# A change to a kernel

A Trainium2 kernel in Tile. Each change is traced through the code before it is run; then its result is given, and at the end why.

## The inputs

From the reference program:

~~~python
D_MODEL = 2048
BATCH = 1
SEQ = 256
DEPTH = 1
DN_HEAD_DIM = 128
DN_HEADS = (D_MODEL // 2) // DN_HEAD_DIM
DN_WIDTH = DN_HEADS * DN_HEAD_DIM
CONV_WIDTH = 4
CHUNK = 64
POOL_WINDOWS = (2, 4, 8, 16)
POOL_GROUPS = len(POOL_WINDOWS)
POOL_WIDTH = D_MODEL - DN_WIDTH
POOL_GROUP_DIM = POOL_WIDTH // POOL_GROUPS
MIX_WIDTH = DN_WIDTH + POOL_WIDTH
IN_COLS = 4 * DN_WIDTH + 2 * DN_HEADS + POOL_WIDTH
N_EXPERTS = 16
N_GROUPS = 4
EXPERTS_PER_GROUP = N_EXPERTS // N_GROUPS
TOP_K = 2
D_EXPERT = 1024
DISPATCH_BLOCK = 128
PLE_DIM = 256
ALPHA = (2.0 * DEPTH) ** 0.25
BETA_INIT = (8.0 * DEPTH) ** -0.25
LN_EPS = 1e-5
RMS_EPS = 1e-6
kernel_name = "hybrid_deltanet_pool_groupmoe_deepnorm"
_drawn_inputs = setup_inputs
def setup_inputs(seed: int = 0) -> dict:
    key = jax.random.key(seed)
    ks = jax.random.split(key, 24)
    f32 = jnp.float32
    nrm = lambda k, shape: jax.random.normal(k, shape, f32)
    dt = jnp.exp(jax.random.uniform(ks[5], (DEPTH, DN_HEADS), f32, math.log(1e-3), math.log(1e-1)))
    return {
        "x": nrm(ks[0], (BATCH, SEQ, D_MODEL)),
        "p": nrm(ks[1], (DEPTH, BATCH, SEQ, PLE_DIM)),
        "w_in": nrm(ks[2], (DEPTH, D_MODEL, IN_COLS)) * D_MODEL ** -0.5,
        "conv_w": nrm(ks[3], (DEPTH, CONV_WIDTH, 3 * DN_WIDTH)) * CONV_WIDTH ** -0.5,
        "a_log": jnp.log(jax.random.uniform(ks[4], (DEPTH, DN_HEADS), f32, 1.0, 16.0)),
        "dt_bias": dt + jnp.log(-jnp.expm1(-dt)),
        "dn_norm_w": 1.0 + 0.02 * nrm(ks[6], (DEPTH, DN_HEAD_DIM)),
        "pool_w": nrm(ks[7], (DEPTH, POOL_GROUPS, POOL_GROUP_DIM, POOL_GROUP_DIM)) * POOL_GROUP_DIM ** -0.5,
        "pool_scale": 1.0 + 0.1 * nrm(ks[8], (DEPTH, POOL_WIDTH)),
        "w_out": nrm(ks[9], (DEPTH, MIX_WIDTH, D_MODEL)) * (MIX_WIDTH ** -0.5 * BETA_INIT),
        "ln1_g": 1.0 + 0.02 * nrm(ks[10], (DEPTH, D_MODEL)),
        "ln1_b": 0.02 * nrm(ks[11], (DEPTH, D_MODEL)),
        "w_router": nrm(ks[12], (D_MODEL, N_EXPERTS)) * D_MODEL ** -0.5,
        "b_router": 0.01 * nrm(ks[13], (N_EXPERTS,)),
        "w_e_gate": nrm(ks[14], (DEPTH, N_EXPERTS, D_MODEL, D_EXPERT)) * D_MODEL ** -0.5,
        "w_e_up": nrm(ks[15], (DEPTH, N_EXPERTS, D_MODEL, D_EXPERT)) * D_MODEL ** -0.5,
        "w_e_down": nrm(ks[16], (DEPTH, N_EXPERTS, D_EXPERT, D_MODEL)) * (D_EXPERT ** -0.5 * BETA_INIT),
        "ln2_g": 1.0 + 0.02 * nrm(ks[17], (DEPTH, D_MODEL)),
        "ln2_b": 0.02 * nrm(ks[18], (DEPTH, D_MODEL)),
        "w_ple_proj": nrm(ks[19], (DEPTH, PLE_DIM, D_MODEL)) * (PLE_DIM ** -0.5 * BETA_INIT),
        "w_ple_gate": nrm(ks[20], (DEPTH, D_MODEL, D_MODEL)) * D_MODEL ** -0.5,
    }
def setup_inputs(seed=0):
    import zlib
    import numpy as np
    out = dict(_drawn_inputs(seed))
    spreads = {}
    factors = {'dn_norm_w': 3.555, 'ln2_g': 2.948, 'ln2_b': 2.963}
    for name, (base, spread) in spreads.items():
        noise = np.random.default_rng([zlib.crc32(name.encode()), seed]).standard_normal(out[name].shape)
        drawn = base * np.exp(spread * noise) if base else spread * noise
        out[name] = __import__('jax').numpy.asarray(drawn.astype(out[name].dtype))
    for name, factor in factors.items():
        out[name] = (out[name] * factor).astype(out[name].dtype)
    return out
~~~

## The kernel

This version passes the check below. Parts that the changes do not touch are left out, as marked.

~~~python
import math
from collections import deque
from itertools import chain
from contextlib import ExitStack
import concourse.bass as bass
import concourse.tile as tile
from concourse import mybir
from concourse.bass import ds
F32 = mybir.dt.float32
F32R = mybir.dt.float32r
I32 = mybir.dt.int32
AF = mybir.ActivationFunctionType
# ... lines 13 to 15 left out
D = 2048
S = 256
NB = S // 128
NE = 16
DE = 1024
PLE = 256
SL = 64
FAR = 4096.0
KC = D // 128
# ... lines 25 to 31 stand in the diff
DA, DS, DU, DT, DV, DW, DR, DN = (6, 8), (12, 10), (3, 3), (4, 4), (6, 2), (3, 3), (4, 4), (14, 8)
DH = 128
NH = 8
CONV = 4
ALPHA = 2.0 ** 0.25
LN_EPS = 1e-5
RMS_EPS = 1e-6
def trunk(tc, x, p, w_in, conv_w, a_log, dt_bias, dn_norm_w, pool_w, pool_scale, w_out,
          ln1_g, ln1_b, w_router, b_router, w_e_gate, w_e_up, w_e_down, ln2_g, ln2_b,
# ... lines 41 to 43 left out
    with es:
        es.enter_context(tc.manual_schedule())
        const = es.enter_context(tc.tile_pool(name="const", bufs=1, side="left"))
        rawH = es.enter_context(tc.tile_pool(name="rawH", bufs=4, side="left"))
# ... lines 48 to 50 left out
        ident = const.tile([128, 128], F32, name="ident")
# ... lines 52 to 57 left out
        nc.gpsimd.affine_select(ident, ones, pattern=[[-1, 128]], base=0, channel_multiplier=1,
# ... lines 59 to 76 left out
        mhalf = const.tile([128, 1], F32, name="mhalf")
# ... lines 78 to 80 left out
        slot = const.tile([128, SL], F32, name="slot")
        nc.gpsimd.iota(slot, pattern=[[1, SL]], base=0, channel_multiplier=0, allow_small_or_imprecise_dtypes=True)
        tri4 = const.tile([128, 4, 4], F32, name="tri4")
# ... lines 84 to 88 left out
        def rsqrt(dst, src):
# ... lines 90 to 92 left out
            nc.gpsimd.tensor_tensor(dst, src, mhalf.to_broadcast([128, n]), op=ALU.pow)
        hlH = head.enter_context(tc.tile_pool(name="hlH", bufs=8, side="left"))
        ypool = head.enter_context(tc.tile_pool(name="ypool", bufs=1, side="left"))
        yh = ypool.tile([128, KC, S], F32R, name="yh")
        yl = ypool.tile([128, KC, S], F32R, name="yl")
# ... lines 98 to 101 left out
        pp = post.enter_context(tc.tile_pool(name="pp", bufs=4, space=PSUM))
        pd = mix.enter_context(tc.tile_pool(name="pd", bufs=4, space=PSUM))
        xh = dn.tile([128, KC, S], F32R, name="xh")
        xl = dn.tile([128, KC, S], F32R, name="xl")
# ... lines 106 to 113 left out
        xs = [[t1k("x0"), t1k("x1")] for t in range(NB)]
# ... lines 115 to 213 left out
        def delta(hg, st):
# ... lines 215 to 315 left out
            for n, b in enumerate(LEVELS):
# ... lines 317 to 331 left out
                pt = psd("pt").rearrange("p (u c) -> p u c", c=64)
# ... lines 333 to 419 left out
            for hp in range(2):
# ... lines 421 to 426 left out
                yy = y[:, 2 * hp:2 * hp + 2]
# ... lines 428 to 468 left out
        bg = deque([gates()])
        evs, pools = deque(), deque()
        def step():
            for q in (evs, pools, bg):
                while q:
                    try:
                        next(q[0])
                        break
                    except StopIteration:
                        q.popleft()
        def conv(kind, hg, h0, ps):
            hp = (h0, h0 + 1)
            cb = {h: {"q": 0, "k": 8, "v": 16}[kind] + 4 * hg + h for h in hp}
            acc = {h: t256("acc") for h in hp}
# ... lines 483 to 530 left out
                w = rawH.tile([128, 4, 256], F32, name="raw", tag="raw")
# ... lines 532 to 539 left out
        raws = deque([lambda: rawH.tile([128, 2, 512], F32, name="raw", tag="raw")])
        def stream(srcs):
            for s in srcs:
                raws.rotate(1)
                raw = raws[0]()
                nc.sync.dma_start(raw, s.rearrange("(k p) c -> p k c", p=128))
                hi = hlH.tile([128, 2, 512], F32R, name="hi", tag="hl")
                lo = hlH.tile([128, 2, 512], F32R, name="lo", tag="hl")
                for k in range(2):
                    nc.scalar.copy(hi[:, k], raw[:, k])
                    nc.vector.tensor_sub(lo[:, k], raw[:, k], hi[:, k])
                    yield (hi, lo)
        def win_srcs():
            for kind, hg in order:
                c = base[kind] + 512 * hg
                for k in range(0, KC, 2):
                    yield w_in[k * 128:(k + 2) * 128, c:c + 512]
        def wout_srcs():
            for cs, ks in wout_order:
                for c in cs:
                    for k in ks:
                        yield w_out[k * 128:(k + 2) * 128, c * 512:(c + 1) * 512]
        wout_order = [((0, 1), (8, 10, 12, 14, 0, 2)), ((0, 1), (4, 6)), ((2,), range(0, KC, 2)), ((3,), range(0, KC, 2))]
        ws = stream(chain(win_srcs(), wout_srcs()))
        ready = deque()
        for n in range(LOOK):
            xload(n)
            xpose(2 * n)
            for _ in range(2):
                ready.append(next(ws))
        for gidx, (kind, hg) in enumerate(order):
            if kind == "q":
                bg.append(delta(hg, st[hg]))
            banks = [pp.tile([128, 2, 256], F32, name="pp", tag="pp") for _ in range(2)]
            for k0 in range(0, KC, 2):
                if gidx == 0:
                    if LOOK + k0 // 2 < 4:
                        xload(LOOK + k0 // 2)
                    if k0 + 2 * LOOK < KC:
                        xpose(k0 + 2 * LOOK)
                hi, lo = ready[0]
                for bk in range(2):
                    nxt = next(ws, None)
                    if nxt:
                        ready.append(nxt)
                    for h in (2 * bk, 2 * bk + 1):
                        hc = slice(h * 128, (h + 1) * 128)
                        o = banks[bk][:, h % 2]
                        for k in range(2):
                            kk = k0 + k
                            first = kk == 0 and h % 2 == 0
                            last = kk == KC - 1
                            for n, (a, b) in enumerate(((hi, xh), (hi, xl), (lo, xh))):
                                nc.tensor.matmul(o, a[:, k, hc], b[:, kk], start=(first and n == 0), stop=(last and n == 2),
                                                 skip_group_check=True)
                        if h % 2 and k0 == KC - 2:
                            evs.append(evac(kind, hg, h - 1, banks[bk]))
                        step()
                ready.popleft()
                ready.popleft()
            if gidx == 0:
                xs = None
        acc = {}
        def wout(c, ks, first, last):
            if first:
                acc[c] = [pp.tile([128, 512], F32, name="pp", tag="pp") for _ in range(NB)]
            for k0 in ks:
                hi, lo = ready[0]
                for k in range(2):
                    nxt = next(ws, None)
                    if nxt:
                        ready.append(nxt)
                    for t in range(NB):
                        ts_ = slice(t * 128, (t + 1) * 128)
                        for n, (a, b) in enumerate(((yh, hi), (yh, lo), (yl, hi))):
                            nc.tensor.matmul(acc[c][t], a[:, k0 + k, ts_], b[:, k], start=(first and k0 == ks[0] and k == 0 and n == 0),
                                             stop=(last and k0 == ks[-1] and k == 1 and n == 2))
                        step()
                ready.popleft()
                ready.popleft()
        for c in (0, 1):
            wout(c, wout_order[0][1], True, False)
# ... lines 622 to 628 stand in the diff
        spool["raw"] = rawH
# ... lines 630 to 635 stand in the diff
            return hl.tile([128, 1040], dtype, name=name, tag="hl")[:, 0:1024]
        def n16(name):
            return const.tile([128, NB, NE], F32, name=name)
        pm_ = post.enter_context(tc.tile_pool(name="pm", bufs=3, space=PSUM))
        plg = post.enter_context(tc.tile_pool(name="plg", bufs=1, space=PSUM))
        def pm():
            return pm_.tile([128, 512], F32, name="pm", tag="pm")
        rw = hl_tile("rw")
        wr, wg1, wb1 = (rw[:, n * 256:(n + 1) * 256].rearrange("p (k e) -> p k e", e=NE) for n in range(3))
        sums = rw[:, 768:800].rearrange("p (a e) -> p a e", e=NE)
        br = rw[:, 800:816]
        cols = hl_tile("cols")
        nc.scalar.dma_start(wr, w_router.rearrange("(k p) e -> p k e", p=128))
        nc.scalar.dma_start(br, b_router[None, :].to_broadcast([128, NE]))
        for n, v in enumerate((ln1_g, ln1_b, ln2_g, ln2_b)):
            nc.scalar.dma_start(cols[n * KC:(n + 1) * KC, 0:128], v.rearrange("(b c) -> b c", c=128))
        for n, v in enumerate((ln1_g, ln1_b)):
# ... lines 653 to 655 left out
        nc.gpsimd.tensor_tensor(below, le, ident, op=ALU.subtract)
        lncol = const.tile([128, 4, KC], F32, name="lncol")
        ln1p = const.tile([128, 2, 2, 8], F32, name="ln1p")
        gw, bw = (const.tile([128, NE], F32, name=n) for n in ("gw", "bw"))
        def router_weights():
# ... lines 661 to 663 left out
            nc.tensor.transpose(ps[:, 0:64], cols[0:64, 0:128], ident[0:64, 0:64])
            for j in range(2):
                nc.tensor.transpose(ps[:, 64 + j * 16:80 + j * 16], cols[0:16, 640 + j:896:2], ident[0:16, 0:16])
            yield
            nc.vector.tensor_copy(lncol.rearrange("p a k -> p (a k)"), ps[:, 0:64])
            nc.vector.tensor_copy(ln1p.rearrange("p j n q -> p (j n q)"), ps[:, 64:96])
            for n, v in enumerate((wg1, wb1)):
                nc.vector.tensor_tensor(v, wr, lncol[:, n, :, None].to_broadcast([128, KC, NE]), op=ALU.mult)
                nc.vector.tensor_reduce(sums[:, n], v.rearrange("p k e -> p e k"), axis=AX.X, op=ALU.add)
# ... lines 673 to 679 left out
            nc.vector.tensor_tensor(bw, ps[:, 16:32], br, op=ALU.add)
# ... lines 681 to 683 left out
        def rows256(w, row):
            return w[row, :].rearrange("(p j) f -> p j f", j=2)
# ... lines 686 to 689 left out
        todo = deque((("rows", w, e * D + q * 256, j), "whole") for e in range(NE) for w in (wg, wu) for q in range(8) for j in range(2))
        loaded = deque()
        def begin(tag):
            n = min(SLOTS[tag][1], len(todo))
            raw, slot_ = slot_tile(tag), [tag, n]
            new = [todo.popleft() for _ in range(n)]
            srcs = [v for v, _ in new]
            parts = [raw[:, i * 1024:(i + 1) * 1024] for i in range(n)]
            if n == 2 and srcs[0][0] == srcs[1][0] == "rows" and srcs[0][1:3] == srcs[1][1:3]:
                load(rows256(srcs[0][1], slice(srcs[0][2], srcs[0][2] + 256)), raw)
            else:
                for v, part in zip(srcs, parts):
# ... lines 702 to 708 stand in the diff
            cs = slice(c * 512, (c + 1) * 512)
            for t in range(NB):
                nc.vector.scalar_tensor_tensor(x1[:, t, cs], xr[:, t], ALPHA, acc[t], op0=ALU.mult, op1=ALU.add)
            for t in range(NB):
                nc.vector.bn_stats(stats[:, t, c], x1[:, t, cs])
            yield
            xT = hl_tile("xT").rearrange("p (t k c) -> p t k c", t=NB, c=128)
            for t in range(NB):
                ps = pm()
                for j in range(4):
                    d = c * 512 + j * 128
                    nc.tensor.transpose(ps[:, j * 128:(j + 1) * 128], x1[:, t, d:d + 128], ident)
                nc.scalar.copy(xT[:, t].rearrange("p k c -> p (k c)"), ps)
# ... lines 722 to 727 left out
        bg.append(router_weights())
        def run(gen):
            for _ in gen:
                pass
        for cs, ks in wout_order[1:]:
            for c in cs:
                xr = slot_tile("pre").rearrange("p (t c) -> p t c", t=NB)
                nc.sync.dma_start(xr, x[:, c * 512:(c + 1) * 512].rearrange("(t p) c -> p t c", p=128))
                for k0 in ks:
                    wout(c, (k0,), c > 1 and k0 == ks[0], k0 == ks[-1])
                    if (c == 2 and k0 % 4 == 2 or c == 3) and len(loaded) < 2 * RING:
# ... lines 739 to 751 stand in the diff
        def layer_stats(tag):
            mv = const.tile([128, NB, 2], F32, name="mv" + tag)
            rs = const.tile([128, NB], F32, name="rs" + tag)
            for t in range(NB):
                nc.vector.bn_aggr(mv[:, t], stats[:, t])
            nc.vector.tensor_scalar(rs, mv[:, :, 1], LN_EPS, None, op0=ALU.add)
# ... lines 758 to 760 left out
        def busy(n):
            ps = pm()
            for _ in range(n):
                nc.tensor.matmul(ps, ident, rw[:, 0:512], start=True, stop=True)
        busy(B0)
        nmr = const.tile([128, NB], F32, name="nmr")
        nc.vector.scalar_tensor_tensor(nmr, mv[:, :, 0], -1.0, rs, op0=ALU.mult, op1=ALU.mult)
        def standardise(c):
            for t in range(NB):
                v = x1[:, t, c * 512:(c + 1) * 512]
                nc.scalar.activation(v, v, AF.Identity, bias=nmr[:, t:t + 1], scale=rs[:, t:t + 1])
        standardise(0)
        pr, sel, w4, gate, M, posx = (n16(n) for n in ("pr", "sel", "w4", "gate", "M", "posx"))
        c2 = [const.tile([128, NB], F32, name=f"c2{i}") for i in range(3)]
        q4 = [cols[:, n:n + 128].rearrange("p (n i j) -> p n i j", i=4, j=4) for n in (384, 512)]
        g4 = [const.tile([128, 8], F32, name=f"g4{i}") for i in range(2)]
        bc = lambda a, n: a[:, :, None].to_broadcast([128, NB, n])
        for t in range(NB):
            nc.vector.scalar_tensor_tensor(pr[:, t], gw, mv[:, t, 0:1], pL[:, t], op0=ALU.mult, op1=ALU.subtract)
        nc.vector.tensor_scalar(c2[0], rs, -1.0, None, op0=ALU.mult)
        for t in range(NB):
            nc.vector.scalar_tensor_tensor(pr[:, t], pr[:, t], c2[0][:, t:t + 1], bw, op0=ALU.mult, op1=ALU.add)
        nc.vector.tensor_reduce(c2[0], pr, axis=AX.X, op=ALU.max)
        nc.vector.tensor_tensor(pr, pr, bc(c2[0], NE), op=ALU.subtract)
        nc.scalar.activation(pr, pr, AF.Exp)
        for c in range(1, 4):
            standardise(c)
        def ranks(dst, v, n):
            a, b = q4[0][:, 0:n], q4[1][:, 0:n]
            vj = v[:, :, None, :].to_broadcast([128, n, 4, 4])
            vi = v[:, :, :, None].to_broadcast([128, n, 4, 4])
            nc.vector.tensor_tensor(a, vj, vi, op=ALU.is_equal)
            nc.vector.tensor_tensor(b, vj, vi, op=ALU.is_gt)
            nc.vector.tensor_tensor(a, a, tri4[:, None].to_broadcast([128, n, 4, 4]), op=ALU.mult)
            nc.vector.tensor_add(a, a, b)
            nc.vector.tensor_reduce(dst, a, axis=AX.X, op=ALU.add)
        g44 = lambda a: a.rearrange("p t (g i) -> p (t g) i", i=4)
        ranks(g44(sel), g44(pr), 8)
        nc.vector.tensor_scalar(sel, sel, 1.5, None, op0=ALU.is_lt)
        nc.vector.tensor_mul(w4, pr, sel)
        nc.vector.tensor_reduce(g4[0], g44(w4), axis=AX.X, op=ALU.add)
        ranks(g4[1].rearrange("p (t g) -> p t g", g=4), g4[0].rearrange("p (t g) -> p t g", g=4), NB)
        nc.vector.tensor_scalar(g4[1], g4[1], 0.5, None, op0=ALU.is_lt)
        gb = g4[1][:, :, None].to_broadcast([128, 8, 4])
        nc.vector.tensor_tensor(g44(M), g44(sel), gb, op=ALU.mult)
        ps = pm().rearrange("p (a e) -> p a e", e=NE)
        nc.tensor.matmul(ps[:, 0], below, M[:, 0], start=True, stop=True)
        nc.tensor.matmul(ps[:, 1], all1, M[:, 0], start=True, stop=False)
        nc.tensor.matmul(ps[:, 1], below, M[:, 1], start=False, stop=True)
        nc.tensor.matmul(ps[:, 2], all1, M[:, 0], start=True, stop=False)
        nc.tensor.matmul(ps[:, 2], all1, M[:, 1], start=False, stop=True)
# ... lines 812 to 823 stand in the diff
            nc.vector.tensor_mul(w4, pr, M)
            nc.vector.tensor_reduce(c2[0], w4, axis=AX.X, op=ALU.add)
            nc.vector.reciprocal(c2[1], c2[0])
            nc.vector.tensor_tensor(gate, w4, bc(c2[1], NE), op=ALU.mult)
        nbk = const.tile([128, NE], F32, name="nbk")
        cnt = const.tile([128, NE], F32, name="cnt")
        ntot = const.tile([128, 1], F32, name="ntot")
        ntoti = const.tile([128, 1], I32, name="ntoti")
        head.close()
        keep = es.enter_context(tc.tile_pool(name="keep", bufs=1, side="left"))
        r0 = keep.tile([128, NB, D], F32, name="r0")
        evac = es.enter_context(tc.tile_pool(name="evac", bufs=6, side="right"))
        def keep_tile(name, dtype=F32):
            return keep.tile([128, 1040], dtype, name=name, tag="X", bufs=4)
        def x_tiles():
            return [keep_tile("X")[:, 0:1024].rearrange("p (k s) -> p k s", s=128) for _ in range(2)]
# ... lines 840 to 845 stand in the diff
            eng.tensor_tensor(lo, raw, hi, op=ALU.subtract)
            return hi, lo
        def onehot(q):
            P = keep.tile([128, NB, 2, SL], F32, name="P", tag="P", bufs=2)
            for t in range(NB):
                nc.vector.tensor_tensor(P[:, t], slot[:, None, :].to_broadcast([128, 2, SL]),
                                        posx[:, t, 2 * q:2 * q + 2, None].to_broadcast([128, 2, SL]), op=ALU.is_equal)
            return P
        P0 = onehot(0)
# ... lines 855 to 857 left out
        psum = es.enter_context(tc.tile_pool(name="psum", bufs=4, space=PSUM))
        def pa():
            return psum.tile([128, 512], F32, name="pa", tag="pa")
        def pt():
            return psum.tile([128, 512], F32, name="pt", tag="pt")
# ... lines 863 to 869 stand in the diff
                for t in range(NB):
                    for a, v in enumerate(HALVES):
                        nc.tensor.matmul(ps[v], P[:, t, a], x1[:, t, c * 512:(c + 1) * 512], start=(t == 0), stop=(t == NB - 1))
                return ps
            def pairs(c, ps):
                v = xg[c // 2][:, c % 2 * 512:(c % 2 + 1) * 512].rearrange("p (q j r) -> p q j r", q=2, j=2)
                (nc.vector.tensor_copy if c % 2 else nc.scalar.copy)(v, ps.rearrange("p (q r j) -> p q j r", q=2, j=2))
            def turned(c):
                ps = pt()
                for i in range(4):
                    d = c % 2 * 512 + i * 128
                    nc.tensor.transpose(ps[:, i * 128:(i + 1) * 128], xg[c // 2][:, d:d + 128], ident)
                return ps
# ... lines 883 to 897 stand in the diff
            for c in range(1, 4):
                was = pick(c)
                yield
                pairs(c, was)
                now = turned(c - 1)
                yield
                put(c - 1, now)
                was = now = None
            yield
            now = turned(3)
            yield
            put(3, now)
        def gu_evac(acc, raws, tile=evac_tile):
            raw = tile()
            yield
            nc.scalar.copy(raw, acc)
            yield
            yield
            raws.append(raw)
        def hs_tile():
            if len(HS) % 2 == 0:
                pair.append(slot_tile(hs_tag(len(HS) // 2)))
            return pair[-1][:, len(HS) % 2 * 512:(len(HS) % 2 + 1) * 512]
        def hs_tag(pr):
            return "raw" if pr < 4 else "pre"
        HS, pair = [], []
        def hidden(raws, out, tile=hs_tile, temp=evac_tile):
            tr = []
            yield
            for raw in raws:
                ps = pt()
                for f in range(4):
                    nc.tensor.transpose(ps[:, f * 128:(f + 1) * 128], raw[:, f * 128:(f + 1) * 128], ident)
# ... lines 931 to 934 left out
            nc.scalar.activation(h, tr[0], AF.Tanh, scale=0.5)
            yield
            yield
            nc.vector.scalar_tensor_tensor(h, h, 1.0, tr[0], op0=ALU.add, op1=ALU.mult)
            hs = tile()
            nc.vector.tensor_mul(hs, h, tr[1])
            yield
            yield
            yield
            out.append(hs.rearrange("p (f a s) -> p a f s", a=2, s=SL))
        def gu_matmuls(acc, X, kk, w):
# ... lines 946 to 961 stand in the diff
        s1 = [const.tile([128, NB], F32, name=f"s1{i}") for i in range(4)]
        ei = const.tile([128, 1], I32, name="ei")
        gv = const.tile([128, 1], F32, name="gv")
# ... lines 965 to 971 stand in the diff
                nc.gpsimd.affine_select(tri[:, 0], tri[:, 0], pattern=[[1, NE], [-1, NE]], base=0, channel_multiplier=0,
                                        compare_op=ALU.is_gt, fill=0.0)
                nc.vector.tensor_tensor(tri[:, 1], nbk[:, None, :].to_broadcast([128, NE, NE]), tri[:, 0], op=ALU.mult)
                first, ind, v16, own = sm
                sum_(first, tri[:, 1])
                nc.vector.tensor_add(v16, first, nbk)
                nc.vector.tensor_scalar(ind, first, icnt, None, op0=ALU.is_le)
                nc.vector.tensor_scalar(v16, v16, icnt, None, op0=ALU.is_gt)
                nc.vector.tensor_mul(ind, ind, v16)
                nc.vector.tensor_mul(v16, ind, slot[:, 0:NE])
                sum_(s1[0][:, 0:1], v16)
                nc.vector.tensor_copy(ei, s1[0][:, 0:1])
                nc.vector.tensor_mul(v16, ind, first)
                sum_(s1[0][:, 0:1], v16)
                nc.vector.tensor_sub(s1[1][:, 0:1], icnt, s1[0][:, 0:1])
                nc.vector.tensor_scalar(s1[1][:, 0:1], s1[1][:, 0:1], float(SL), float(SL), op0=ALU.mult, op1=ALU.add)
# ... lines 988 to 993 left out
                Pv = misc[:, 512:512 + NB * SL].rearrange("p (t s) -> p t s", s=SL)
                for t in range(NB):
                    nc.vector.tensor_scalar(Pv[:, t], slot, s1[2][:, t:t + 1], None, op0=ALU.is_equal)
                e = nc.sync.value_load(ei[0:1, 0:1], min_val=0, max_val=NE - 1)
                Xv = hl_tile("Xv").rearrange("p (k s) -> p k s", s=SL)
# ... lines 999 to 1008 stand in the diff
                for v in HALVES:
                    nc.scalar.activation(gv[v], ps[0:SL, 0:1], AF.Copy, scale=0.5)
                raws, hv = [], []
                for w in (wg, wu):
                    acc = pa()
                    for kk in range(KC):
                        src = rows256(w, ds(e * D + kk // 2 * 256, 256))[:, kk % 2:kk % 2 + 1]
                        gu_matmuls(acc, lambda kk: Xv[:, kk], kk, load(src, hl_tile("raw")))
                    run(gu_evac(acc, raws))
                Xv = acc = None
                run(hidden(raws, hv, lambda: hl_tile("hv")[:, 0:512]))
                raws = None
                ps = pt()
                for t in range(NB):
                    nc.tensor.transpose(ps[0:SL, t * 128:(t + 1) * 128], Pv[:, t], ident)
# ... lines 1024 to 1029 stand in the diff
                    for f0 in range(0, 8, 2):
                        src = wd[ds(e * DE + f0 * 128, 256), cs].rearrange("(k p) c -> p k c", p=128)
                        w = load(src, hl_tile("raw"))
# ... lines 1033 to 1038 stand in the diff
                    for t in range(NB):
                        ps = pt()
# ... lines 1041 to 1048 stand in the diff
        LAST = len(CH) - 1
        FINE = 2
        EMB = {32 * 9 + 12: (0, 1), 32 * 11 + 12: (2, 3)}
        left = len(todo)
        plain, todo = todo, deque()
        for i, v in enumerate(plain, NE * 2 * KC - left):
            for n in EMB.get(i, ()):
                todo.append((("cols", cols_src(w_ple_proj, 0, PLE, n * 512, 512)), "split"))
            todo.append(v)
        at = {}
        def spread(n, first, last):
            return [first + i * (last - first) // max(n - 1, 1) for i in range(n)]
        for c, (c0, w) in enumerate(CH):
            npc = w // 128
            total = NE * npc
            plan = {}
            if c:
                p0, pw_ = CH[c - 1]
                per = 1024 // pw_
                if c > FINE:
                    for n, i in enumerate(GATES if c == LAST else spread(KC // per, *GSP)):
                        plan.setdefault(i, []).append(("gate", n * per, cols_src(w_ple_gate, p0, pw_, n * per * 128, per * 128)))
                else:
                    for cb, i in enumerate(spread(KC, *GHP)):
# ... lines 1073 to 1077 left out
                    plan.setdefault(KEEP[n], []).append(("keep", n, cols_src(w_ple_gate, c0, w, n * 512, 512)))
            at[c] = plan
            for i in range(total):
                for what, _, src in plan.get(i, ()):
                    if src is not None:
                        todo.append((("cols", src), what if what in ("hold", "keep") else "split"))
# ... lines 1084 to 1091 stand in the diff
                return
# ... lines 1093 to 1111 stand in the diff
                raw, tag, kind = loaded.popleft()
                if kind == "hold":
                    held[kind].append((raw, tag))
                    raw = None
                    continue
                if kind == "keep":
                    hi, lo = late_pair()
                    nc.scalar.copy(hi, raw)
# ... lines 1120 to 1133 left out
        ready = deque()
        def take():
            nxt = next(sp, None)
            if nxt:
                ready.append(nxt)
# ... lines 1139 to 1144 stand in the diff
            raw, tag = next_piece()
            use(*args, raw)
            freed(tag)
        def combine_cols(q, bank):
            P = onehot(q)
# ... lines 1150 to 1152 left out
            for a, v in enumerate(HALVES):
                for t in range(NB):
                    nc.tensor.matmul(pg[v, q:q + 1], P[:, t, a], gate[:, t, 2 * q + a:2 * q + a + 1], start=(t == 0), stop=(t == NB - 1))
            pg = None
            ps = pt()
            for t in range(NB):
                nc.tensor.transpose(ps[:, t * 128:(t + 1) * 128], P[:, t].rearrange("p n s -> p (n s)"), ident)
            for _ in range(3):
                yield
            nc.scalar.activation(gs[:, q:q + 1], bank[0][:, q:q + 1], AF.Copy, scale=0.5)
            nc.scalar.copy(C[:, q], ps[:, 0:S])
            if q == NE // 2 - 1:
                bank.clear()
            yield
        ends, gq = deque(), deque()
        def estep(q):
            if q:
                try:
                    next(q[0])
                except StopIteration:
                    q.popleft()
# ... lines 1174 to 1176 left out
        def embed_in():
            raw = slot_tile("pre")
# ... lines 1179 to 1181 left out
            ps = pt()
            for k in range(2):
                for t in range(NB):
                    nc.tensor.transpose(ps[:, k * S + t * 128:k * S + (t + 1) * 128], raw[:, t * PLE + k * 128:t * PLE + (k + 1) * 128], ident)
# ... lines 1186 to 1188 left out
            v = slot_tile("pre", F32R)
            nc.scalar.copy(v[:, 0:512], ps)
            nc.vector.tensor_sub(v[:, 512:1024], ps, v[:, 0:512])
            pT.extend((v[:, 0:512], v[:, 512:1024]))
            freed(["pre", 1])
        def embed_out(dst, ps):
            yield
            nc.scalar.copy(dst, ps)
        def embed(n, w):
            for t in range(NB):
                if n == 0:
                    PP[t] = slot_tile("ring")
                ps = pt()
# ... lines 1202 to 1204 left out
                                         start=(k == 0 and i == 0), stop=(k == 1 and i == 2))
                ends.append(embed_out(PP[t][:, n * 512:(n + 1) * 512], ps))
                ps = None
            if n == 3:
                pT.clear()
# ... lines 1210 to 1219 stand in the diff
                owed.extend(["ring"] * 2)
                ends.append(embed_in())
# ... lines 1222 to 1231 stand in the diff
                C = C[:, 0:2048].rearrange("p (e s) -> p e s", s=S)
                P0 = None
                bank = [pt()]
                ends.append(chain(*(combine_cols(q, bank) for q in range(NE // 2))))
            own = lambda kk, X=X, v=HALVES[e % 2]: X[kk // 8][:, kk % 8, v]
            raws = []
# ... lines 1238 to 1243 stand in the diff
                    step()
                    estep(ends)
                bg.append(gu_evac(acc, raws))
            bg.append(hidden(raws, HS))
        X = own = None
        done = [-1, -1]
        pR, rT = {}, {}
        g2, b2 = lncol[:, 2], lncol[:, 3]
        stats2 = const.tile([128, NB, LAST + 1, 6], F32, name="stats2")
        def combine(c, e, Y):
            w = CH[c][1]
            yy = [evac_tile(F32R)[:, 0:w] for _ in range(2)]
            nc.scalar.activation(yy[0], Y, AF.Copy, scale=gs[:, e:e + 1])
            yield
            nc.vector.scalar_tensor_tensor(yy[1], Y, gs[:, e:e + 1], yy[0], op0=ALU.mult, op1=ALU.subtract)
            done[0] = c * (NE // 2) + e
            Y = None
            for _ in range(CY):
                yield
            if e == 0:
                if w == 512:
                    pR[c] = [pt() for _ in range(NB)]
                else:
                    ps = pt()
                    pR[c] = [ps[:, t * w:(t + 1) * w] for t in range(NB)]
                    ps = None
            for t in range(NB):
                for n in range(2):
                    nc.tensor.matmul(pR[c][t], C[:, e, t * 128:(t + 1) * 128], yy[n], start=(e == 0 and n == 0 and (t == 0 or w == 512)),
                                     stop=(e == NE // 2 - 1 and n == 1), skip_group_check=True)
            if e == NE // 2 - 1:
                yield
                cs = slice(CH[c][0], CH[c][0] + w)
                for t in range(NB):
                    nc.vector.tensor_add(r0[:, t, cs], r0[:, t, cs], pR[c][t])
                del pR[c]
                ends.append(chunk_end(c))
        def rt_tile(dtype):
            return hl.tile([128, 1040], dtype, name="rT", tag="hl")[:, 0:4 * (S + 2)].rearrange("p (k s) -> p k s", k=4)
        def chunk_end(c):
# ... lines 1284 to 1287 left out
            elif kn == 4:
# ... lines 1289 to 1297 left out
            for t in range(NB):
                nc.vector.bn_stats(stats2[:, t, c], r0[:, t, c0:c0 + w])
            yield
            for k0 in range(0, kn, 2):
                yield
                ps = pt()
                for k in range(2):
                    for t in range(NB):
                        d = c0 + (k0 + k) * 128
                        nc.tensor.transpose(ps[:, k * S + t * 128:k * S + (t + 1) * 128], r0[:, t, d:d + 128], ident)
                yield
                for k in range(2):
                    kk = c0 // 128 + k0 + k
                    v = ps[:, k * S:(k + 1) * S]
                    nc.scalar.activation(rT[c][0][:, k0 + k, 0:S], v, AF.Copy, scale=g2[:, kk:kk + 1])
                    if c >= FINE:
                        nc.vector.scalar_tensor_tensor(rT[c][1][:, k0 + k, 0:S], v, g2[:, kk:kk + 1], rT[c][0][:, k0 + k, 0:S],
# ... lines 1315 to 1321 left out
        def scale_row(c):
            c0, w = CH[c]
            gc = hl_tile("gc")[:, 0:w].rearrange("p (k j) -> p k j", j=128)
            nc.gpsimd.tensor_copy(gc, g2[:, c0 // 128:(c0 + w) // 128, None].to_broadcast([128, w // 128, 128]))
            yield
            yield
            ps = pt()
            for k in range(w // 128):
                nc.tensor.transpose(ps[:, k * 128:(k + 1) * 128], gc[:, k], ident)
            gc = None
# ... lines 1332 to 1396 left out
        for _ in range(4):
            step()
        for c, (c0, w) in enumerate(CH):
            npc = w // 128
            wait = deque()
            def item(what, n):
# ... lines 1403 to 1413 left out
                elif what == "gate":
                    g = next_piece()[0]
                    wait.extend((n + j, g) for j in range(per))
            def waiting():
                n, g = wait.popleft()
# ... lines 1419 to 1421 left out
            for e in range(NE // 2):
                while c * (NE // 2) + e - 2 > done[0]:
                    step()
                Y = pa()[:, 0:w]
# ... lines 1426 to 1448 left out
                Y = None
# ... lines 1450 to 1470 left out
        def mean_gate(n, t):
            cs = slice(n % 2 * 512, (n % 2 + 1) * 512)
# ... lines 1473 to 1514 left out
        for _ in range(2):
# ... lines 1516 to 1532 left out
        ps = pt()
# ... lines 1534 to 1537 left out
        ps = None
# ... lines 1539 to 1569 left out
~~~

## The check

Each version is built for the chip and then run in the instruction-level simulator with its race detector on. The run must end, and the outputs must be finite and agree with the reference within bounds. A version can fail by a data race, a semaphore race, a deadlock, NaN or inf, wrong values, a read of memory that it has not written, or a refusal by the build. The simulator fills memory that was never written with NaN and refuses most reads of bytes that still belong to an earlier tile. Tile gives a tile its slot at its first write; tiles of one tag take their slots in the order in which the code first writes them, while other ready work may be reordered; a deadlock over slots is found when the kernel is built.

## Change 1, to the kernel above

~~~diff
--- before.py
+++ after.py
@@ -25,7 +25,7 @@
 LOOK = 3
 LOOKP = 2
 B0, B1 = 5, 1
-RING, HTS, HLN, OVER = 5, 3, 8, 2
+RING, HTS, HLN = 5, 3, 6
 SW, ADDV = 6, (7,)
 GATES, KEEP, GSP, GHP, CR, CE, CY, GY = (9, 13, 15, 18), (22, 24, 26, 28), (8, 30), (11, 60), 24, 26, 2, 0
 G0, G1 = 14, 15
@@ -622,7 +622,7 @@
         while evs or pools or bg:
             step()
         mix.close()
-        SLOTS = {"ring": (RING, 2), "ht": (HTS, 2), "pre": (6, 1), "raw": (4, 1)}
+        SLOTS = {"ring": (RING, 2), "ht": (HTS, 2), "pre": (8, 1), "raw": (4, 1), "X": (4, 1)}
         tok = es.enter_context(tc.tile_pool(name="tok", bufs=1, side="right"))
         hl = es.enter_context(tc.tile_pool(name="hl", bufs=HLN, side="right"))
         spool = {n: es.enter_context(tc.tile_pool(name=n, bufs=SLOTS[n][0], side="right")) for n in ("ring", "pre")}
@@ -630,6 +630,8 @@
         x1 = tok.tile([128, NB, D], F32, name="x1", tag="x1")
         def slot_tile(tag, dtype=F32):
             bufs, n = SLOTS[tag]
+            if tag == "X":
+                return keep_tile("lent", dtype)[:, 0:1024]
             return spool[tag].tile([128, 1024 * n], dtype, name=tag, tag=tag, bufs=bufs)
         raws.append(lambda: slot_tile("pre").rearrange("p (k c) -> p k c", k=2))
         def hl_tile(name, dtype=F32):
@@ -702,7 +704,6 @@
                     load(rows256(v[1], slice(v[2], v[2] + 256))[:, v[3]:v[3] + 1] if v[0] == "rows" else v[1], part)
             for part, (_, kind) in zip(parts, new):
                 loaded.append((part, slot_, kind))
-        row4 = {}
         stats = const.tile([128, NB, 4, 6], F32, name="stats")
         pL = plg.tile([128, NB, NE], F32, name="pL")
         def mixed(c, xr, acc):
@@ -739,13 +740,8 @@
                         begin("ring")
                 bg.append(mixed(c, xr, acc.pop(c)))
                 xr = None
-                if c == 1:
-                    for n, v in (("g", ln1_g), ("b", ln1_b)):
-                        for h in range(2):
-                            row4[n, h] = hl_tile("row")
-                            nc.scalar.dma_start(row4[n, h], v[None, h * 1024:(h + 1) * 1024].to_broadcast([128, 1024]))
-        for tag in ("raw", "pre"):
-            for _ in range(SLOTS[tag][0]):
+        for tag, n in (("raw", 4), ("pre", 8)):
+            for _ in range(n):
                 begin(tag)
         while bg:
             step()
@@ -812,12 +808,13 @@
         busy(B1)
         nc.vector.tensor_scalar(posx, M, -FAR, FAR, op0=ALU.mult, op1=ALU.add)
         nc.vector.tensor_tensor(posx, posx, ps[:, 0:2], op=ALU.add)
-        def choice():
+        def beyond():
             nc.vector.tensor_scalar(nbk, cnt, float(SL), None, op0=ALU.is_gt)
             for n in range(2, S // SL):
                 nc.vector.scalar_tensor_tensor(nbk, cnt, float(n * SL), nbk, op0=ALU.is_gt, op1=ALU.add)
             nc.vector.tensor_reduce(ntot, nbk, axis=AX.X, op=ALU.add)
             nc.vector.tensor_copy(ntoti, ntot)
+        def choice():
             nc.vector.tensor_reduce(c2[1], pr, axis=AX.X, op=ALU.add)
             nc.vector.reciprocal(c2[2], c2[1])
             nc.vector.tensor_tensor(pr, pr, bc(c2[2], NE), op=ALU.mult)
@@ -840,6 +837,9 @@
         spool["ht"] = keep
         for _ in range(HTS):
             begin("ht")
+        for _ in range(2):
+            begin("X")
+        nc.gpsimd.memset(r0, 0.0)
         def split(raw, tile=hl_tile, eng=nc.vector):
             hi, lo = tile("hi", F32R), tile("lo", F32R)
             nc.scalar.copy(hi, raw)
@@ -863,7 +863,27 @@
         def evac_tile(dtype=F32):
             return evac.tile([128, 512], dtype, name="evac", tag="evac")
         HALVES = (slice(0, SL), slice(SL, 128))
-        def gather(P, X, raw=False):
+        def scaled_in(v, ps, k, n, eng):
+            for i in range(n):
+                g, b = (ln1p[:, (k + i) % 2, a, (k + i) // 2:(k + i) // 2 + 1] for a in range(2))
+                if eng is nc.vector:
+                    nc.vector.tensor_scalar(v[:, i], ps[:, i], g, b, op0=ALU.mult, op1=ALU.add)
+                else:
+                    nc.scalar.activation(v[:, i], ps[:, i], AF.Identity, bias=b, scale=g)
+        def channels(t, k):
+            d = k // 2 * 256 + k % 2
+            return x1[:, t, d:d + 256 - k % 2:2]
+        def gather0(P, X):
+            for c in range(4):
+                ps = pt().rearrange("p (k s) -> p k s", s=128)
+                for i in range(4):
+                    for t in range(NB):
+                        nc.tensor.matmul(ps[:, i], channels(t, 4 * c + i), P[:, t].rearrange("p n s -> p (n s)"),
+                                         start=(t == 0), stop=(t == NB - 1))
+                scaled_in(X[c // 2][:, c % 2 * 4:c % 2 * 4 + 4], ps, 4 * c, 4, nc.vector if c % 2 else nc.scalar)
+                ps = None
+                yield
+        def gather(P, X):
             xg = [hl_tile("xg") for _ in range(2)]
             def pick(c):
                 ps = pt()
@@ -883,15 +903,7 @@
             def put(c, ps):
                 v = X[c // 2][:, c % 2 * 4:c % 2 * 4 + 4]
                 ps = ps.rearrange("p (k s) -> p k s", s=128)
-                if not raw:
-                    (nc.vector.tensor_copy if c % 2 else nc.scalar.copy)(v, ps)
-                    return
-                for i in range(4):
-                    g, b = (ln1p[:, i % 2, n, 2 * c + i // 2:2 * c + i // 2 + 1] for n in range(2))
-                    if c % 2:
-                        nc.vector.tensor_scalar(v[:, i], ps[:, i], g, b, op0=ALU.mult, op1=ALU.add)
-                    else:
-                        nc.scalar.activation(v[:, i], ps[:, i], AF.Identity, bias=b, scale=g)
+                scaled_in(v, ps, 4 * c, 4, nc.vector if c % 2 else nc.scalar)
             was, now = pick(0), None
             yield
             pairs(0, was)
@@ -946,16 +958,35 @@
             for h, v in enumerate(HALVES):
                 nc.tensor.matmul(acc[v], X(kk), w[:, h * 512:(h + 1) * 512], start=(kk == 0), stop=(kk == KC - 1))
         gs = const.tile([128, NE // 2], F32, name="gs")
+        beyond()
         Xs = [x_tiles()]
-        run(gather(P0, Xs[0], True))
-        choice()
-        for t in range(NB):
-            for h in range(2):
-                v = x1[:, t, h * 1024:(h + 1) * 1024]
-                nc.vector.tensor_tensor(v, v, row4["g", h], op=ALU.mult)
-                nc.vector.tensor_tensor(v, v, row4["b", h], op=ALU.add)
-                nc.scalar.mul(r0[:, t, h * 1024:(h + 1) * 1024], v, ALPHA)
-        row4 = None
+        first = gather0(P0, Xs[0])
+        for _ in range(2):
+            next(first)
+        lna = const.tile([128, 2, KC], F32, name="lna")
+        def residual():
+            nc.vector.tensor_scalar(lna, lncol[:, 0:2], ALPHA, None, op0=ALU.mult)
+            for c in range(4):
+                cs = slice(c * 512, (c + 1) * 512)
+                for a in range(2):
+                    gc = hl_tile("gc")[:, 0:512].rearrange("p (k j) -> p k j", j=128)
+                    nc.gpsimd.tensor_copy(gc, lna[:, a, 4 * c:4 * c + 4, None].to_broadcast([128, 4, 128]))
+                    for _ in range(3):
+                        yield
+                    ps = pt()
+                    for k in range(4):
+                        nc.tensor.transpose(ps[:, k * 128:(k + 1) * 128], gc[:, k], ident)
+                    gc = None
+                    yield
+                    for t in range(NB):
+                        v = ps
+                        if a == 0:
+                            v = evac_tile()
+                            nc.vector.tensor_tensor(v, x1[:, t, cs], ps, op=ALU.mult)
+                        nc.vector.tensor_add(r0[:, t, cs], r0[:, t, cs], v)
+                        v = None
+                        yield
+                    ps = None
         icnt = const.tile([128, 1], F32, name="icnt")
         nc.gpsimd.memset(icnt, 0.0)
         sm = [v[:, 0] for v in (pr, sel, w4, M)]
@@ -965,7 +996,7 @@
         sum_ = lambda o, v: nc.vector.tensor_reduce(o, v, axis=AX.X, op=ALU.add)
         def overflow():
             trips = nc.values_load(ntoti[0:1, 0:1], min_val=0, max_val=(2 * S - 1) // (SL + 1))
-            with tc.For_i(0, trips, 1):
+            with tc.If(trips > 0, preferred_fallthrough_block=False), tc.For_i(0, trips, 1):
                 misc = hl_tile("misc")
                 tri = misc[:, 0:512].rearrange("p (n i j) -> p n i j", i=NE, j=NE)
                 nc.gpsimd.memset(tri[:, 0], 1.0)
@@ -999,10 +1030,9 @@
                 for c in range(2):
                     ps = pt().rearrange("p (j s) -> p j s", s=SL)
                     for i in range(8):
-                        d = c * 1024 + i // 2 * 256 + i % 2
                         for t in range(NB):
-                            nc.tensor.matmul(ps[:, i], x1[:, t, d:d + 256 - i % 2:2], Pv[:, t], start=(t == 0), stop=(t == NB - 1))
-                    nc.scalar.copy(Xv[:, c * 8:c * 8 + 8], ps)
+                            nc.tensor.matmul(ps[:, i], channels(t, 8 * c + i), Pv[:, t], start=(t == 0), stop=(t == NB - 1))
+                    scaled_in(Xv[:, c * 8:c * 8 + 8], ps, 8 * c, 8, nc.scalar)
                 ps = pt()
                 for t in range(NB):
                     nc.tensor.matmul(ps[0:SL, 0:1], Pv[:, t], s1[3][:, t:t + 1], start=(t == 0), stop=(t == NB - 1))
@@ -1024,6 +1054,7 @@
                 Cv = hl_tile("Cv", F32R)[:, 0:S]
                 nc.scalar.copy(Cv[0:SL], ps[0:SL, 0:S])
                 nc.scalar.copy(Cv[SL:128], ps[0:SL, 0:S])
+                misc = tri = Pv = ps = None
                 for c in range(4):
                     cs = slice(c * 512, (c + 1) * 512)
                     Y = pa()
@@ -1033,6 +1064,7 @@
                         for i, v in enumerate(HALVES):
                             f = f0 + i
                             nc.tensor.matmul(Y[v], hv[0][:, f // 4, f % 4], w[:, i * 512:(i + 1) * 512], start=(f0 == 0), stop=(f0 == 6))
+                        w = None
                     yy = hl_tile("yy", F32R).rearrange("p (n c) -> p n c", n=2)
                     nc.scalar.activation(yy[:, 0], Y, AF.Copy, scale=gv)
                     nc.vector.scalar_tensor_tensor(yy[:, 1], Y, gv, yy[:, 0], op0=ALU.mult, op1=ALU.subtract)
@@ -1041,8 +1073,10 @@
                         for n in range(2):
                             nc.tensor.matmul(ps, Cv[:, t * 128:(t + 1) * 128], yy[:, n], start=(n == 0), stop=(n == 1))
                         nc.vector.tensor_add(r0[:, t, cs], r0[:, t, cs], ps)
+                        ps = None
+                    Y = yy = None
                 nc.vector.tensor_scalar(icnt, icnt, 1.0, None, op0=ALU.add)
-                misc = tri = Pv = Xv = raws = hv = acc = Cv = Y = yy = ps = None
+                raws = hv = Cv = None
         def cols_src(w, r0_, rn, c0, cn):
             return w[r0_:r0_ + rn, c0:c0 + cn].rearrange("(k p) c -> p k c", p=128)
         CH = [(0, 512), (512, 512), (1024, 512), (1536, 256), (1792, 256)]
@@ -1084,8 +1118,17 @@
                 n = 1024 // w * 128
                 e, q = i // (2 * npc) * 2 + i % 2, i % (2 * npc) // 2
                 todo.append((("cols", cols_src(wd, e * DE + q * n, n, c0, w)), "whole"))
-        spare = deque()
-        owed = []
+        spare = {1: deque(), 2: deque()}
+        owed = ["X"] * 2
+        def lend():
+            while todo:
+                if spare[2]:
+                    begin(spare[2].popleft())
+                elif len(spare[1]) > 1:
+                    for _ in range(2):
+                        begin(spare[1].popleft())
+                else:
+                    return
         def freed(slot_):
             slot_[1] -= 1
             if slot_[1]:
@@ -1093,19 +1136,18 @@
             if slot_[0] in owed:
                 owed.remove(slot_[0])
             else:
-                spare.append(slot_[0])
-                while todo and spare:
-                    begin(spare.popleft())
+                spare[SLOTS[slot_[0]][1]].append(slot_[0])
+                lend()
         held = {k: deque() for k in ("hold", "keep")}
         late = deque()
         def late_tile(dtype=F32):
-            return slot_tile((late or spare).popleft(), dtype)[:, 0:1024]
+            return slot_tile((late or spare[1] or spare[2]).popleft(), dtype)[:, 0:1024]
         def late_pair():
             if late2:
                 return late2.pop(0), late2.pop(0)
             if len(late) > 1:
                 return late_tile(F32R), late_tile(F32R)
-            v = slot_tile(spare.popleft(), F32R)
+            v = slot_tile(spare[2].popleft(), F32R)
             return v[:, 0:1024], v[:, 1024:2048]
         def pieces():
             while loaded:
@@ -1139,6 +1181,8 @@
         def next_piece():
             take()
             return ready.popleft()
+        choice()
+        overflow()
         for _ in range(LOOKP):
             take()
         def with_piece(use, *args):
@@ -1210,10 +1254,8 @@
                 freed(["pre", 1])
         for e in range(NE):
             pr = e // 2
-            if e == OVER:
-                while bg:
-                    step()
-                overflow()
+            if e == 1:
+                ends.append(residual())
             if e == 7:
                 owed.extend(["pre"] * 2)
             if e == 8:
@@ -1222,10 +1264,10 @@
             if e % 2 == 0:
                 X = Xs[pr]
                 owed.append(hs_tag(pr))
-                if e + 2 < NE:
-                    P0 = onehot(pr + 1)
-                    Xs.append(x_tiles())
-                    bg.append(gather(P0, Xs[-1]))
+            elif e + 1 < NE:
+                P0 = onehot(pr + 1)
+                Xs.append(x_tiles())
+                bg.append(gather(P0, Xs[-1]))
             if e == NE - 1:
                 C = tok.tile([128, 4096], F32R, name="C", tag="x1")
                 late2 = [C[:, 2048 + n * 1024:3072 + n * 1024] for n in range(2)]
@@ -1238,6 +1280,8 @@
             for m in range(2):
                 acc = pa()
                 for kk in range(KC):
+                    if e == m == 0 and kk in (0, 4):
+                        next(first)
                     for n in EMB.get(32 * e + KC * m + kk, ()):
                         embed(n, next_piece()[0])
                     with_piece(gu_matmuls, acc, own, kk)
~~~

### Trace

1. The diff, in order.
   - Constants: `OVER` goes; `HLN` 8 to 6.
   - `SLOTS`: `"pre"` 6 to 8, new `"X": (4, 1)`. `slot_tile("X")` borrows `keep_tile` slots.
   - `row4`, its four `hl` tiles and its DMAs go. Eight `pre` pieces are begun.
   - `choice` is split into `beyond` and `choice`.
   - Two `begin("X")`, and `nc.gpsimd.memset(r0, 0.0)`.
   - `scaled_in`, `channels` and `gather0` are new; `put` always scales.
   - The in-place scaling of `x1` becomes `residual`, which adds into `r0`.
   - `overflow` gains a `tc.If`, scales `Xv`, drops names, and moves before the expert loop.
   - `spare` is split by slot size; `lend` is new.
   - The gather of the next pair moves from even `e` to odd `e`; `next(first)` is called at `kk` 0 and 4 of `e` 0.

2. Space. The `hl` tile is 1040·4 = 4160 B, so two fewer free 8320 B. Two more `pre` tiles take 2·4096 = 8192 B. The new const tile `lna` is 2·16·4 = 128 B. The net is 8192 + 128 − 8320 = 0 B. The `keep` tag `"X"` keeps `bufs=4` and the shape [128, 1040], so borrowing adds nothing.

3. Who orders the `X` slots? First writes: lent 1, lent 2, then `Xs[0]` halves, then `Xs[1]` from `gather`. Pieces loaded before the loop: ring 5·2 = 10, raw 4, pre 8, ht 3·2 = 6, X 2, in all 30. Expert 0 consumes 2·16 = 32, so the lent pieces are numbers 28 and 29, used in `m = 1` of `e = 0`. `owed = ["X"] * 2` swallows both frees. `Xs[1]` is first written in `e = 1`, behind those readers. Pair 2 is written during `e = 3` and takes pair 0's slots, last read in `e = 1`. No cycle there.

4. Does `gather0` fill `X` before the matmuls read it? Two `next(first)` write `c` 0 and 1, that is `kk` 0 to 7. At `e == m == 0` and `kk` 0, `c = 2` writes `kk` 8 to 11; at `kk` 4, `c = 3` writes 12 to 15. Each is issued before its reader. The generator stays suspended with `P` and `X` in its frame; does that hold slots? `Xs` in the passing code keeps every pair in a list, 16 tiles over 4 slots, and `x1` stays bound while `C` takes its tag, so a live name does not hold a slot there.

5. Channel order. `channels(t, k)` starts at `k // 2 * 256 + k % 2` with step 2; for `k = 15` it starts at 1793 and ends at 2048, 128 elements. `pairs` stores parity before `r`, so block `i` of `turned` is the same set. `scaled_in` takes `ln1p[:, (k+i)%2, a, (k+i)//2]`; with `k = 4c` this equals the removed index `2*c + i//2`. In `overflow`, `k = 8c` gives 0..7 for the last index. The [128,1] scalars share F32, as the Trainium skill's VectorE page requires. Empty slots now hold the bias rather than 0, but their `P` columns are zero, so `C` drops them.

6. PSUM groups in `gather0`: four 128-column groups share a bank, each closed by `t = 1` before the next `start`. The Trainium skill's PSUM page says that clearing affects bits, not data, so the finished columns survive.

7. Residual algebra. The old value was ALPHA·(x1·g + b). Now `gc` broadcasts `lna[p,a,4c+k]`, the transpose puts row value `k*128+p` on every partition, and `r0` gets x1·ALPHA·g, then ALPHA·b. Each VectorE instruction has one PSUM operand at most. `r0` was zeroed by `memset`, and `overflow` adds before `residual`; addition commutes. `x1` is no longer overwritten, and both gathers scale after picking.

8. Does `residual` end before `C` takes the `x1` tag at `e = 15`? It yields 8·(3+1+2) = 48 times. `estep(ends)` runs 32 times per expert from `e = 1`, so it ends in `e = 2`. `embed_in` joins only at `e = 8`.

9. Is the gather, now begun in odd `e`, done before the next even `e`? `bg` then holds `gu_evac` (3 yields), `hidden` (about ten; a few lines are left out), and `gather` with 1 + 6 + 1 + 1 = 9 yields. That is about 22 of 32 steps, with the last `put` on the next one. `put` 3 lands inside `e = 1`; the same count holds for `e = 13`, so `x1` is free well before `C`. For PSUM, `pt` has 4 slots: `residual` holds one over two steps while `bg` takes about one per step, so it stays under four.

10. Order of `choice` and `overflow`. `sm` reuses `pr`, `sel`, `w4` and `M` as scratch, so `gate` must be computed first; the new order is `choice()` then `overflow()`. `pr = e // 2` rebinds the name only later. `nbk` and `ntoti` are produced by `beyond()` before `values_load`. The local `first` in `overflow` does not touch the generator.

11. Lending. `lend` refills one double at once, but singles only two at a time, so at most one single idles. Towards the end four `pre` singles remain beside ring 3 and ht 3, so `loaded` does not starve. By `e = 7` the circulation is 10 + 6 + 8 = 24 pieces, so two `pre` frees come within 32 pieces, before `embed_in`. The last branch of `late_pair` draws only from `spare[2]`, so the slice `1024:2048` is in range.

12. Slots of `hl`, now 6. `row4`'s four are gone. In `overflow` the peak is `misc`, `Xv` and streamed `raw`; later `hv`, `Cv`, `w`, `yy`. In the expert loop `xg` takes two, `gc` one, and each split `w_ple_proj` piece two (`hi` and `lo`). In the column chunks `rT` and split pieces also draw on this tag, with allocation lines left out, so that demand cannot be counted; the printed lines show no cycle.

13. The `tc.If` encloses the whole loop, and the count is loaded outside it. No printed tile is half-written across it: `gather0` has set `ps = None`, and its second half goes to another `X` tile.

14. Weighing: no certain fault was met. The riskiest new access is the `X` slot lent to weight pieces, closed by the count 28 and 29 below 32 and by `owed`. The remaining risk is an `hl` slot cycle in unseen lines. The forecast is a pass.

Verdict before the run: it passes the check (chance of passing: 73 in 100).

### Result

The version passed the check. It also gave the right result on a Trainium2 chip.

## Why change 1 passed

A near version deadlocked:

~~~text
DeadlockException: Deadlock detected!
Tile misc_5022 (needed by I-5009, BassTileConditionalBlock from kernel.py::1001) is waiting for a slot of tag 'hl' of pool 'hl' (bufs=8); only 2 of that tag's slots are held (by lent_4815, lent_4817), but this control-flow block can't start until as many are free as its body uses.
If the tiles on a line above must be live at the same time, raise bufs= for their tag or give some of them another tag.
  line 1612, in kernel: with tile.TileContext(nc) as tc:
~~~

From that version to this one:

~~~diff
--- before.py
+++ after.py
@@ -26,5 +26,5 @@
 LOOKP = 2
 B0, B1 = 5, 1
-RING, HTS, HLN = 5, 3, 8
+RING, HTS, HLN = 5, 3, 6
 SW, ADDV = 6, (7,)
 GATES, KEEP, GSP, GHP, CR, CE, CY, GY = (9, 13, 15, 18), (22, 24, 26, 28), (8, 30), (11, 60), 24, 26, 2, 0
@@ -623,5 +623,5 @@
             step()
         mix.close()
-        SLOTS = {"ring": (RING, 2), "ht": (HTS, 2), "pre": (6, 1), "raw": (4, 1), "hl": (HLN, 1), "X": (4, 1)}
+        SLOTS = {"ring": (RING, 2), "ht": (HTS, 2), "pre": (8, 1), "raw": (4, 1), "X": (4, 1)}
         tok = es.enter_context(tc.tile_pool(name="tok", bufs=1, side="right"))
         hl = es.enter_context(tc.tile_pool(name="hl", bufs=HLN, side="right"))
@@ -631,6 +631,4 @@
         def slot_tile(tag, dtype=F32):
             bufs, n = SLOTS[tag]
-            if tag == "hl":
-                return hl_tile("lent", dtype)
             if tag == "X":
                 return keep_tile("lent", dtype)[:, 0:1024]
@@ -743,5 +741,5 @@
                 bg.append(mixed(c, xr, acc.pop(c)))
                 xr = None
-        for tag, n in (("raw", 4), ("pre", 6), ("hl", 2)):
+        for tag, n in (("raw", 4), ("pre", 8)):
             for _ in range(n):
                 begin(tag)
@@ -1262,5 +1260,5 @@
                 owed.extend(["pre"] * 2)
             if e == 8:
-                owed.extend(["ring"] * 2 + ["hl"] * 2)
+                owed.extend(["ring"] * 2)
                 ends.append(embed_in())
             if e % 2 == 0:
~~~

The place that could most easily break is `with tc.If(trips > 0, preferred_fallthrough_block=False), tc.For_i(0, trips, 1):`. Its body draws `misc`, `Xv`, streamed `raw`, `hv`, `Cv` and `yy` from tag `hl`.

The rule comes from the message, which says of this block that it can't start until as many slots of the tag are free as its body uses.

The near version had `hl` at 8 and ran `("hl", 2)` through `begin`, so `lent_4815` and `lent_4817` held two slots. The remaining six of eight were not enough. The message does not print how many the body uses; since six of six suffice in the passing version, what decides is that none is held, not that more are free. Its order of pieces was ring 10, raw 4, pre 6, hl 2, which puts the lent ones at 20 and 21. They are read only by `with_piece` in expert 0, which the code writes after `overflow()`. The block waited for slots whose readers come behind it.

Here the two extra early pieces come from `"pre": (8, 1)`, `HLN` is 6, and `hl_tile("lent", dtype)` is gone. Printed `hl` users before the block, such as `rw` and `cols`, have had their last printed access, `gather0` takes no `hl` tile, and the `take()` calls that prime the pieces follow `overflow()`. All six slots can therefore come free. The pieces loaded by then lie in the tags `ring`, `raw`, `pre`, `ht` and `X`, which the printed body does not take.

The trace in hindsight. The recounts agree: a space change of 0 B, 30 pieces before the loop with the lent ones at 28 and 29, 48 yields in `residual`, 9 in `gather`.

The pass was reached without the deciding check. Step 13 looked only for tiles "half-written across it", and step 12 listed the `hl` demand but did not ask which `hl` slots are held when the block starts. Step 14 left an `hl` cycle to "unseen lines", while the near fault stands in printed ones.

Step 9 (`hidden`'s yields) and step 12 (column chunks) rested partly on left-out lines. The result settles both doubts for this build and for the check's inputs.

To carry over. When buffers are lent to prefetched data ahead of a conditional or loop block, check for each tag the block's body uses whether any slot is held by a tile whose last reader is written after the block.
